# A change to a kernel

A Trainium2 kernel in Tile. Each change is traced through the code before it is run; then its result is given, and at the end why.

## The inputs

From the reference program:

~~~python
D_MODEL = 1024
BATCH = 1
SEQ = 1024
DEPTH = 1
CHUNK = 64
D_MIX = D_MODEL
D_HGRN = D_MIX // 2
D_CONV = D_MIX - D_HGRN
HGRN_HEAD_DIM = 128
HGRN_HEADS = D_HGRN // HGRN_HEAD_DIM
CONV_WIDTH = 3
CONV_GROUPS = 8
EPS = 1e-6
IN_COLS = 4 * D_HGRN + 4 * D_CONV
kernel_name = "hgrn2_shortconv_parallel_hybrid"
_drawn_inputs = setup_inputs
def setup_inputs(seed: int = 0) -> dict:
    key = jax.random.key(seed)
    ks = jax.random.split(key, 9)
    f32 = jnp.float32
    x = jax.random.normal(ks[0], (BATCH, SEQ, D_MODEL), f32)
    norm_gain = 1.0 + 0.02 * jax.random.normal(ks[1], (DEPTH, D_MODEL), f32)
    w_in = jax.random.normal(ks[2], (DEPTH, D_MODEL, IN_COLS), f32) * D_MODEL ** -0.5
    lb_logits = 1.0 + 0.1 * jax.random.normal(ks[3], (DEPTH + 1, D_HGRN), f32)
    conv_w = jax.random.normal(ks[4], (DEPTH, CONV_WIDTH, D_CONV), f32) * CONV_WIDTH ** -0.5
    hgrn_norm_gain = 1.0 + 0.02 * jax.random.normal(ks[5], (DEPTH, D_HGRN), f32)
    conv_norm_gain = 1.0 + 0.02 * jax.random.normal(ks[6], (DEPTH, D_CONV), f32)
    w_out = jax.random.normal(ks[7], (DEPTH, D_MIX, D_MODEL), f32) * D_MIX ** -0.5
    final_norm_gain = 1.0 + 0.02 * jax.random.normal(ks[8], (D_MODEL,), f32)
    return {"x": x, "norm_gain": norm_gain, "w_in": w_in, "lb_logits": lb_logits,
            "conv_w": conv_w, "hgrn_norm_gain": hgrn_norm_gain,
            "conv_norm_gain": conv_norm_gain, "w_out": w_out,
            "final_norm_gain": final_norm_gain}
def setup_inputs(seed=0):
    import zlib
    import numpy as np
    out = dict(_drawn_inputs(seed))
    spreads = {}
    factors = {}
    for name, (base, spread) in spreads.items():
        noise = np.random.default_rng([zlib.crc32(name.encode()), seed]).standard_normal(out[name].shape)
        drawn = base * np.exp(spread * noise) if base else spread * noise
        out[name] = __import__('jax').numpy.asarray(drawn.astype(out[name].dtype))
    for name, factor in factors.items():
        out[name] = (out[name] * factor).astype(out[name].dtype)
    return out
~~~

## The kernel

This version passes the check below.

~~~python
import heapq
from contextlib import ExitStack
import concourse.bass as bass
import concourse.tile as tile
from concourse import mybir
from concourse.masks import make_identity
from concourse._compat import with_exitstack
F32 = mybir.dt.float32
F32R = mybir.dt.float32r
I32 = mybir.dt.int32
AF = mybir.ActivationFunctionType
ALU = mybir.AluOpType
PSUM = bass.MemoryType.PSUM
P = 128
D = 1024
S = 1024
NK = D // P
NT = S // P
W = 512
NH = 4
CH = 64
EPS = 1e-6
NWARM = 8
STEP = 18
NLAG = 40
AHEAD = 200
TLAG = 6
C_NG, C_HLB, C_CW, C_CG, C_HG = 0, 8, 16, 28, 32
NCOL = 36
A11, A12, A22, S1, S2, S3, S4 = range(7)
OPERAND = {"M1": (A11, "B11"), "M2": (A12, "B21"), "M3": (S4, "B22"), "M4": (A22, "T4"), "M5": (S1, "T1"),
           "M6": (S2, "T2"), "M7": (S3, "T3")}
ORDER = ["M1", "M5", "M2", "M6", "M3", "M4", "M7"]
ORDER0 = ["M1", "M2", "M5", "M4", "M6", "M3", "M7"]
class Stream:
    def __init__(self, nc):
        self.T, self.n, self.heap, self.seq = nc.tensor, 0, [], 0
    def mm(self, *args, **kw):
        self.T.matmul(*args, **kw)
        self.n += 1
        if self.heap and self.heap[0][0] <= self.n:
            heapq.heappop(self.heap)[2]()
    def later(self, delay, fn):
        heapq.heappush(self.heap, (self.n + delay, self.seq, fn))
        self.seq += 1
    def flush(self):
        while self.heap:
            heapq.heappop(self.heap)[2]()
@with_exitstack
def hybrid_block(ctx: ExitStack, tc: tile.TileContext, xT, x, wv, wpair, wout, cols, fgain, out):
    nc = tc.nc
    A, V, G, T = nc.scalar, nc.vector, nc.gpsimd, nc.tensor
    const = ctx.enter_context(tc.tile_pool(name="const", bufs=1))
    hip = ctx.enter_context(tc.tile_pool(name="hip", bufs=5))
    lop = ctx.enter_context(tc.tile_pool(name="lop", bufs=5))
    rawp = ctx.enter_context(tc.tile_pool(name="rawp", bufs=4))
    tpool = ctx.enter_context(tc.tile_pool(name="tpool", bufs=3))
    tmp = ctx.enter_context(tc.tile_pool(name="tmp", bufs=8))
    qk = ctx.enter_context(tc.tile_pool(name="qk", bufs=2))
    sm = ctx.enter_context(tc.tile_pool(name="sm", bufs=2))
    dram = ctx.enter_context(tc.tile_pool(name="dram", bufs=2, space=bass.MemoryType.DRAM))
    psa = ctx.enter_context(tc.tile_pool(name="psa", bufs=1, space=PSUM))
    psb = ctx.enter_context(tc.tile_pool(name="psb", bufs=4, space=PSUM))
    ctx.enter_context(tc.manual_schedule(engines={mybir.EngineType.PE, mybir.EngineType.SP}))
    pe = Stream(nc)
    BUFS = {"tmp": 8, "keep": 4, "cn": 3}
    def t512(name, tag="tmp"):
        return tmp.tile([P, W], F32, tag=tag, name=name, bufs=BUFS[tag])
    def bank_a(i, name):
        return psa.tile([P, W], F32, tag=f"ps{i}", name=name)
    def f32(ap):
        return ap.bitcast(F32)
    XH = const.tile([P, 7, 4, W], F32R, name="XH")
    XL = const.tile([P, 7, 4, W], F32R, name="XL")
    rst = const.tile([P, NT], F32, name="rst")
    vo = const.tile([P, NT, W], F32, name="vo")
    mb = const.tile([P, 4, S], F32, name="mb")
    col = const.tile([P, NCOL], F32, name="col")
    epsc = const.tile([P, 1], F32, name="epsc")
    ones = const.tile([P, 1], F32, name="ones")
    zeros = const.tile([P, 1], F32, name="zeros")
    ident = const.tile([P, P], F32, name="ident")
    pa = [bank_a(t, f"pv{t}") for t in range(4)]
    V.memset(zeros, 0.0)
    V.memset(epsc, EPS)
    V.memset(ones, 1.0)
    for _ in range(NWARM):
        T.matmul(pa[3][:, :P], zeros.to_broadcast([P, P]), zeros.to_broadcast([P, P]), start=True, stop=True)
    make_identity(nc, ident)
    x0 = {}
    def x_at(hf, k):
        return x0[k] if hf == 0 else mb[:, k % 4, (k // 4) * W:(k // 4 + 1) * W]
    def v_parts(hf, k):
        b = ((S2, S1), (S3, S4))[hf][k // 4]
        return XH[:, b, k % 4, :], XL[:, b, k % 4, :]
    wvs = {}
    def split(hi, lo, src, eng=V):
        A.copy(hi, src)
        eng.tensor_tensor(lo, src, f32(hi), op=ALU.subtract)
    def load_wv(k):
        if k < 4:
            hi, lo = XH[:, A22, k, :], XL[:, A22, k, :]
        else:
            hi = hip.tile([P, W], F32R, tag="hi", name=f"wvh{k}")
            lo = lop.tile([P, W], F32R, tag="lo", name=f"wvl{k}")
        raw = rawp.tile([P, W], F32, tag="raw", name=f"wv{k}")
        nc.sync.dma_start(raw, wv[k])
        split(hi, lo, raw)
        wvs[k] = hi, lo
    sqacc = []
    V_ORDER = [range(NK), [4, 5, 6, 7, 0, 1, 2, 3]]
    def load_x(hf, k):
        if hf == 0:
            x0[k] = t512(f"x0_{k}")
        at = x_at(hf, k)
        hi, lo = v_parts(hf, k)
        g = col[:, C_NG + k:C_NG + k + 1]
        nc.sync.dma_start(at, xT[k, :, hf * W:(hf + 1) * W])
        if hf == 0 and k == 0:
            nc.sync.dma_start(col, cols)
        A.activation(hi, at, AF.Copy, scale=g)
        V.scalar_tensor_tensor(lo, at, g, f32(hi), op0=ALU.mult, op1=ALU.subtract)
        if hf == 1:
            i = V_ORDER[1].index(k)
            sq = t512(f"sx{k}", "cn" if i < 3 else "keep") if i < 7 else qk.tile([P, W], F32, tag="kh", name="sx")
            with tc.high_priority(AHEAD):
                A.activation(sq, at, AF.Square)
                if i == 0:
                    sqacc.append(sq)
                else:
                    G.tensor_tensor(sqacc[0], sqacc[0], sq, op=ALU.add)
    ssx = const.tile([P, 4], F32, name="ssx")
    def row_sum(t):
        xr = vo[:, 2 * t:2 * t + 2, :]
        nc.sync.dma_start(xr, x[t * P:(t + 1) * P, :].rearrange("p (a c) -> p a c", c=W))
        A.activation(xr, xr, AF.Square, accum_out=ssx[:, t:t + 1])
    def stats(hf):
        src = ssx
        if hf == 1:
            src = psb.tile([P, 4], F32, tag="ps", name="pst")
            for t in range(4):
                T.matmul(src[:, t:t + 1], sqacc[0][:, t * P:(t + 1) * P], ones, start=True, stop=True)
        r = rst[:, 4 * hf:4 * hf + 4]
        with tc.high_priority(AHEAD):
            A.activation(r, src, AF.Sqrt, bias=epsc, scale=1.0 / D)
            V.reciprocal(r, r)
    def normalise(hf):
        pr = psb.tile([P, W], F32, tag="ps", name=f"pr{hf}")
        for t in range(4):
            T.transpose(pr[:, t * P:(t + 1) * P], rst[:, 4 * hf + t:4 * hf + t + 1].to_broadcast([P, P]), ident)
        for k in (0, 4, 1, 5, 2, 6, 3, 7):
            at = x_at(hf, k)
            with tc.high_priority(AHEAD):
                V.scalar_tensor_tensor(at, at, col[:, C_NG + k:C_NG + k + 1], pr, op0=ALU.mult, op1=ALU.mult)
    def split_a(b, eng, ks=range(4)):
        for k in ks:
            at = x_at(*{A11: (0, k), A12: (0, k + 4), A22: (1, k + 4)}[b])
            split(XH[:, b, k, :], XL[:, b, k, :], at, eng)
    SUMS = {S3: ((0, 0), (0, 0), (1, 0), ALU.subtract), S1: ((1, 0), (1, 0), (1, 4), ALU.add),
            S2: ((1, 4), (1, 4), (0, 0), ALU.subtract), S4: ((0, 4), (0, 4), (1, 4), ALU.subtract)}
    def x_sum(which, k, eng):
        (h0, k0), (h1, k1), (h2, k2), op = SUMS[which]
        eng.tensor_tensor(x_at(h0, k + k0), x_at(h1, k + k1), x_at(h2, k + k2), op=op)
    def split_sum(which, k):
        h0, k0 = SUMS[which][0]
        split(XH[:, which, k, :], XL[:, which, k, :], x_at(h0, k + k0))
    def v_mms(hf, tiles, k):
        xh, xl = v_parts(hf, k)
        wh, wl = wvs[k]
        for t, p_ in enumerate(tiles):
            c = slice(t * P, (t + 1) * P)
            pe.mm(p_, xh[:, c], wh, start=(k == V_ORDER[hf][0]), stop=False)
            pe.mm(p_, xh[:, c], wl, start=False, stop=False)
            pe.mm(p_, xl[:, c], wh, start=False, stop=(k == V_ORDER[hf][-1]))
    def v_out(hf, tiles):
        for t, p_ in enumerate(tiles):
            with tc.high_priority(AHEAD):
                A.activation(vo[:, 4 * hf + t, :], p_, AF.Copy, scale=rst[:, 4 * hf + t:4 * hf + t + 1])
    pe.later(7 * 12 + 6, lambda: normalise(0))
    for k in range(NK):
        load_wv(k)
        load_x(0, k)
        if 2 <= k < 6:
            row_sum(k - 2)
        if k == NK - 1:
            stats(0)
        v_mms(0, pa, k)
    for k in V_ORDER[1]:
        load_x(1, k)
    pe.later(34, lambda: stats(1))
    pe.later(47, lambda: normalise(1))
    pb = [psb.tile([P, W], F32, tag="ps", name=f"pv{t}") for t in range(4, 7)]
    mask = const.tile([P, P], F32, name="mask")
    G.memset(mask, 1.0)
    G.affine_select(out=mask, in_=mask, pattern=[[1, P]], compare_op=ALU.is_ge, fill=0.0, base=0,
                    channel_multiplier=-1)
    bones = const.tile([P, 2], F32, name="bones")
    G.memset(bones, 0.0)
    G.memset(bones[0:64, 0:1], 1.0 / 64)
    G.memset(bones[64:128, 1:2], 1.0 / 64)
    NS = 3
    scbuf = [const.tile([P, P], F32, name=f"sc{i}") for i in range(NS)]
    for s_ in scbuf:
        G.memset(s_, 0.0)
    lbt = const.tile([P, 4, NH], F32, name="lbt")
    l0, l1 = col[:, C_HLB:C_HLB + NH], col[:, C_HLB + NH:C_HLB + 2 * NH]
    V.tensor_tensor(lbt[:, 0], l0, l1, op=ALU.max)
    V.tensor_tensor(lbt[:, 1], l0, lbt[:, 0], op=ALU.subtract)
    V.tensor_tensor(lbt[:, 2], l1, lbt[:, 0], op=ALU.subtract)
    ex = const.tile([P, 2, NH], F32, name="ex")
    A.activation(ex, lbt[:, 1:3], AF.Exp)
    V.tensor_tensor(lbt[:, 3], ex[:, 0], ex[:, 1], op=ALU.add)
    V.reciprocal(lbt[:, 3], lbt[:, 3])
    lb = const.tile([P, NH], F32, name="lb")
    V.tensor_tensor(lb, ex[:, 0], lbt[:, 3], op=ALU.mult)
    oml = const.tile([P, NH], F32, name="oml")
    V.tensor_scalar(oml, lb, -1.0, 1.0, op0=ALU.mult, op1=ALU.add)
    noml = const.tile([P, NH], F32, name="noml")
    V.tensor_scalar(noml, oml, -1.0, None, op0=ALU.mult)
    npair = wpair.shape[0]
    wops = {}
    def prep(n):
        b = {}
        for name, i in (("b11", 0), ("b12", 1), ("b21", 3), ("b22", 2)):
            b[name] = rawp.tile([P, W], F32, tag="raw", name=f"{name}_{n}")
            nc.sync.dma_start(b[name], wpair[n, i])
        ops = {}
        def part(name, src):
            hi = hip.tile([P, W], F32R, tag="hi", name=f"h{name}_{n}")
            lo = lop.tile([P, W], F32R, tag="lo", name=f"l{name}_{n}")
            split(hi, lo, src)
            ops[name] = hi, lo
        def diff(name, a, b_, eng):
            t = tpool.tile([P, W], F32, tag="t", name=f"{name}_{n}")
            eng.tensor_tensor(t, a, b_, op=ALU.subtract)
            return t
        t = {}
        def operand(name):
            if name not in t:
                t[name] = {
                    "T1": lambda: diff("t1", b["b12"], b["b11"], G),
                    "T2": lambda: diff("t2", b["b22"], operand("T1"), V),
                    "T3": lambda: diff("t3", b["b22"], b["b12"], V),
                    "T4": lambda: diff("t4", b["b21"], operand("T2"), G),
                }.get(name, lambda: b[name.lower()])()
            return t[name]
        for step in ORDER0 if n == 0 else ORDER:
            part(OPERAND[step][1], operand(OPERAND[step][1]))
        wops[n] = ops
    def product(ps, a, w, first):
        wh_, wl_ = w
        more = {} if first else {"skip_group_check": True}
        for k in range(4):
            c = slice(k * P, (k + 1) * P)
            pe.mm(ps, wh_[:, c], XH[:, a, k, :], start=(first and k == 0), stop=False, **more)
            pe.mm(ps, wh_[:, c], XL[:, a, k, :], start=False, stop=False, **more)
            pe.mm(ps, wl_[:, c], XH[:, a, k, :], start=False, stop=(k == 3), **more)
    free = [1, 2, 3, 0]
    def pair(n, c11, c12, c22, c21, mid=None):
        ops = wops.pop(n)
        ib, id_, ia, ie = free
        free[:] = [ia, id_, ie, ib]
        def keep(name, ps):
            t = t512(f"{name}_{n}", "keep")
            with tc.high_priority(AHEAD):
                A.copy(t, ps)
            return t
        banks = {key: bank_a(i, f"p{key}_{n}") for key, i in (("b", ib), ("d", id_), ("a", ia), ("e", ie))}
        kept = {}
        for i, step in enumerate(ORDER0 if n == 0 else ORDER):
            key, first, name = {"M1": ("b", True, "m1"), "M2": ("a", True, None), "M3": ("d", False, None),
                                "M4": ("e", True, "m4"), "M5": ("d", True, "m5"), "M6": ("b", False, "u2"),
                                "M7": ("b", False, None)}[step]
            ps = banks[key]
            product(ps, OPERAND[step][0], ops[OPERAND[step][1]], first)
            if name is not None:
                kept[name] = keep(name, ps)
            if step == "M2":
                c11(ps, kept["m1"])
            elif step == "M3":
                c12(ps, kept["u2"])
            elif step == "M7":
                c22(ps, kept["m5"])
                c21(ps, kept["m4"])
            if i == 2 and n + 1 < npair:
                prep(n + 1)
            if step == "M6" and mid is not None:
                mid()
    def add(out_, ps, t):
        V.tensor_tensor(out_, ps, t, op=ALU.add)
    def head(h, n):
        gates = [None, None]
        gts = sm.tile([P, NT, 2], F32, tag="gt", name=f"gt{h}")
        qhs = [qk.tile([P, W], F32, tag="qh", name=f"qh{h}_{hf}") for hf in range(2)]
        lbc, omc, nomc = lb[:, h:h + 1], oml[:, h:h + 1], noml[:, h:h + 1]
        def forget(hf):
            def on(ps, t):
                nm = f"{h}_{hf}"
                s_ = t512(f"f{nm}")
                add(s_, ps, t)
                A.activation(s_, s_, AF.Sigmoid)
                kh = qk.tile([P, W], F32, tag="kh", name=f"kh{nm}")
                A.activation(kh, s_, AF.Identity, scale=nomc, bias=omc)
                A.activation(s_, s_, AF.Identity, scale=omc, bias=lbc)
                e = t512(f"e{nm}")
                for c0 in range(0, W, CH):
                    V.tensor_tensor_scan(e[:, c0:c0 + CH], s_[:, c0:c0 + CH], zeros.to_broadcast([P, CH]), 1.0, op0=ALU.mult,
                                         op1=ALU.add)
                ei = t512(f"ei{nm}")
                for c0 in range(0, W, W // 4):
                    V.reciprocal(ei[:, c0:c0 + W // 4], e[:, c0:c0 + W // 4])
                ev = e.rearrange("p (a b c) -> p a b c", b=2, c=CH)
                eiv = ei.rearrange("p (a b c) -> p a b c", b=2, c=CH)
                gt = gts[:, 4 * hf:4 * hf + 4]
                A.copy(gt, ev[:, :, :, CH - 1])
                G.tensor_tensor(kh, kh, ei, op=ALU.mult)
                khv = kh.rearrange("p (a b c) -> p a b c", b=2, c=CH)
                G.tensor_tensor(khv[:, :, 0, :], khv[:, :, 0, :], gt[:, :, 0:1].to_broadcast([P, 4, CH]), op=ALU.mult)
                G.tensor_tensor(ev[:, :, 0, :], ev[:, :, 0, :], eiv[:, :, 0, CH - 1:CH].to_broadcast([P, 4, CH]),
                                op=ALU.mult)
                gates[hf] = kh, e
            return on
        def query(hf):
            def on(ps, t):
                add(qhs[hf], ps, t)
            return on
        pair(n, forget(0), query(0), query(1), forget(1))
        for hf in range(2):
            V.tensor_tensor(qhs[hf], qhs[hf], gates[hf][1], op=ALU.mult)
        gg = sm.tile([P, NT - 1], F32, tag="gg", name=f"gg{h}")
        V.tensor_tensor(gg, gts[:, 0:NT - 1, 1], gts[:, 1:NT, 0], op=ALU.mult)
        kts, states, decayed = {}, {}, {}
        def scores(pr):
            hf, a = divmod(pr, 4)
            n_ = f"{h}_{pr}"
            kp, qp = gates[hf][0][:, a * P:(a + 1) * P], qhs[hf][:, a * P:(a + 1) * P]
            psc = psb.tile([P, 2, P], F32, tag="ps", name=f"psc{n_}")
            T.matmul(psc[:, 0], kp, qp, start=True, stop=True)
            T.transpose(psc[:, 1], kp, ident)
            kts[pr] = sm.tile([P, P], F32, tag="kt", name=f"kt{n_}", bufs=3)
            with tc.high_priority(AHEAD):
                A.copy(kts[pr], psc[:, 1])
                V.copy_predicated(scbuf[(h * NT + pr) % NS], mask.bitcast(I32), psc[:, 0])
        def combine(pr):
            hf, a = divmod(pr, 4)
            n_ = f"{h}_{pr}"
            qp = qhs[hf][:, a * P:(a + 1) * P]
            vp = vo[:, pr, h * P:(h + 1) * P]
            sc, state = scbuf[(h * NT + pr) % NS], states.get(pr)
            po = psb.tile([P, 2, P], F32, tag="ps", name=f"po{n_}")
            if pr < NT - 1:
                T.matmul(po[:, 1], kts[pr], vp, start=True, stop=True)
            if state is not None:
                T.matmul(po[:, 0], qp, state, start=True, stop=False)
            T.matmul(po[:, 0], sc, vp, start=(state is None), stop=True)
            if pr < NT - 1:
                st = sm.tile([P, P], F32, tag="state", name=f"st{n_}")
                g = gg[:, pr:pr + 1]
                with tc.high_priority(AHEAD):
                    if state is None:
                        V.tensor_scalar(st, po[:, 1], g, None, op0=ALU.mult)
                    else:
                        V.scalar_tensor_tensor(st, po[:, 1], g, decayed[pr], op0=ALU.mult, op1=ALU.add)
                states[pr + 1] = st
                if pr < NT - 2:
                    decayed[pr + 1] = sm.tile([P, P], F32, tag="dec", name=f"dec{n_}")
                    A.activation(decayed[pr + 1], st, AF.Copy, scale=gg[:, pr + 1:pr + 2])
            A.copy(vp, po[:, 0])
            sq = sm.tile([P, P], F32, tag="sq", name=f"sq{n_}", bufs=1)
            A.activation(sq, po[:, 0], AF.Square, accum_out=ssa[:, h, pr:pr + 1])
            if pr < NT - 1:
                pe.later(STEP if pr else STEP + 8, lambda: combine(pr + 1))
                if pr < NT - 2:
                    pe.later(1, lambda: scores(pr + 2))
            else:
                head_norm(h)
        pe.later(20, lambda: scores(0))
        pe.later(30, lambda: scores(1))
        pe.later(50, lambda: combine(0))
    ssa = const.tile([P, NH, NT], F32, name="ssa")
    def head_norm(h):
        s = ssa[:, h, :]
        A.activation(s, s, AF.Sqrt, bias=epsc, scale=1.0 / P)
        V.reciprocal(s, s)
        for hf in range(2):
            ov = vo[:, 4 * hf:4 * hf + 4, h * P:(h + 1) * P]
            G.tensor_tensor(ov, ov, s[:, 4 * hf:4 * hf + 4].unsqueeze(2).to_broadcast([P, 4, P]), op=ALU.mult)
    def conv_y(j, hf):
        return mb[:, j, hf * W:(hf + 1) * W]
    def conv_in(j, n):
        cw = [col[:, C_CW + 3 * j + i:C_CW + 3 * j + i + 1] for i in range(3)]
        us = [t512(f"us{j}_{hf}") for hf in range(2)]
        def conv(hf):
            y, cu = conv_y(j, hf), us[hf]
            A.activation(y, cu, AF.Copy, scale=cw[2])
            for i in (1, 2):
                V.scalar_tensor_tensor(y[:, i:], cu[:, :W - i], cw[2 - i], y[:, i:], op0=ALU.mult, op1=ALU.add)
                if hf == 1:
                    V.scalar_tensor_tensor(y[:, :i], us[0][:, W - i:], cw[2 - i], y[:, :i], op0=ALU.mult, op1=ALU.add)
        c1 = t512(f"c{j}_1")
        def on_c0(ps, t):
            c0 = t512(f"c{j}_0")
            add(c0, ps, t)
            V.tensor_tensor(us[0], us[0], c0, op=ALU.mult)
            conv(0)
        def on_u1(ps, t):
            add(us[1], ps, t)
            V.tensor_tensor(us[1], us[1], c1, op=ALU.mult)
        pair(n, lambda ps, t: add(us[0], ps, t), on_c0, lambda ps, t: add(c1, ps, t), on_u1)
        conv(1)
    def conv_out(j, n):
        cg = col[:, C_CG + j:C_CG + j + 1]
        def norm(hf, sq):
            pss = psb.tile([P, 2, 4], F32, tag="ps", name=f"pss{j}_{hf}")
            for t in range(4):
                T.matmul(pss[:, :, t], sq[:, t * P:(t + 1) * P], bones, start=True, stop=True)
            r2 = sm.tile([P, 2, 4], F32, tag="r2", name=f"r2{j}_{hf}")
            A.activation(r2, pss, AF.Sqrt, bias=epsc, scale=1.0)
            V.reciprocal(r2, r2)
            rows = dram.tile([2, 4, P], F32, tag="rows", name=f"rows{j}_{hf}")
            nc.sync.dma_start(rows.rearrange("g t p -> p (g t)"), r2.rearrange("p g t -> p (g t)"))
            rs2 = t512(f"rs2{j}_{hf}", "cn")
            for g in range(2):
                nc.sync.dma_start(rs2[g * 64:(g + 1) * 64, :],
                                  rows[g].rearrange("t p -> (t p)").partition_broadcast(64))
            y = conv_y(j, hf)
            V.scalar_tensor_tensor(y, y, cg, rs2, op0=ALU.mult, op1=ALU.mult)
        def on_b(hf):
            def on(ps, t):
                nm = f"{j}_{hf}"
                y = conv_y(j, hf)
                b = t512(f"b{nm}", "cn")
                add(b, ps, t)
                V.tensor_tensor(y, y, b, op=ALU.mult)
                A.activation(b, y, AF.Square)
                pe.later(NLAG, lambda: norm(hf, b))
            return on
        def on_z(hf):
            def on(ps, t):
                nm = f"{j}_{hf}"
                y = conv_y(j, hf)
                z = t512(f"z{nm}")
                add(z, ps, t)
                sg = t512(f"sg{nm}")
                A.activation(sg, z, AF.Sigmoid)
                G.tensor_tensor(z, z, sg, op=ALU.mult)
                zs[hf] = z
                if hf == 0:
                    G.tensor_tensor(y, y, z, op=ALU.mult)
            return on
        zs = [None, None]
        def on_b1(ps, t):
            on_b(1)(ps, t)
            y = conv_y(j, 1)
            G.tensor_tensor(y, y, zs[1], op=ALU.mult)
        pair(n, on_b(0), on_z(0), on_z(1), on_b1)
    place = {4: (A11, 0), 5: (A11, 2), 6: (A12, 0), 7: (A12, 2), 0: (S2, 0), 1: (S2, 2), 2: (S1, 0), 3: (S1, 2)}
    def mixed(part, k, hf):
        b, u = place[k]
        return part[:, b, u + hf, :]
    def conv_split():
        for k in range(4, 8):
            for hf in range(2):
                hi = mixed(XH, k, hf)
                A.copy(hi, conv_y(k - 4, hf))
                V.tensor_tensor(mixed(XL, k, hf), conv_y(k - 4, hf), f32(hi), op=ALU.subtract)
    def gate_a(i, n, mid=None):
        todo = []
        def on(j, hf):
            def on_(ps, t):
                z = t512(f"za{j}_{hf}")
                sg = qk.tile([P, W], F32, tag="kh", name=f"sga{j}_{hf}")
                add(z, ps, t)
                A.activation(sg, z, AF.Sigmoid)
                G.tensor_tensor(z, z, sg, op=ALU.mult)
                def channels():
                    pt = psb.tile([P, W], F32, tag="ps", name=f"pt{j}_{hf}")
                    for t_ in range(4):
                        T.transpose(pt[:, t_ * P:(t_ + 1) * P], vo[:, 4 * hf + t_, j * P:(j + 1) * P], ident)
                    V.scalar_tensor_tensor(z, pt, col[:, C_HG + j:C_HG + j + 1], z, op0=ALU.mult, op1=ALU.mult)
                    todo.append((j, hf, z))
                pe.later(1, channels)
            return on_
        pair(n, on(2 * i, 0), on(2 * i + 1, 0), on(2 * i + 1, 1), on(2 * i, 1), mid)
        return todo
    def a_split(todo):
        for j, hf, z in todo:
            hi = mixed(XH, j, hf)
            A.copy(hi, z)
            V.tensor_tensor(mixed(XL, j, hf), z, f32(hi), op=ALU.subtract)
    p7 = bank_a(0, "pv7")
    v_out(0, pa)
    tiles = pb + [p7]
    for i, k in enumerate(V_ORDER[1]):
        v_mms(1, tiles, k)
        if i == 0:
            prep(0)
            split_a(A11, V)
        if i == 2:
            split_a(A12, G)
        if i == 3:
            for k_ in range(4):
                x_sum(S3, k_, V)
                x_sum(S1, k_, V)
                split_sum(S1, k_)
        if i >= 4:
            split_a(A22, G, [k])
    v_out(1, tiles)
    for k in range(4):
        x_sum(S2, k, V)
        split_sum(S2, k)
        x_sum(S4, k, G)
        split_sum(S4, k)
    for k in range(4):
        split_sum(S3, k)
    wo = {}
    OUT_ORDER = [4, 5, 6, 7, 0, 1, 2, 3]
    def load_out(n, k):
        i = OUT_ORDER.index(k)
        if n == 1:
            hi, lo = [part[:, (S3, A22)[i // 4], i % 4, :] for part in (XH, XL)]
        elif i >= 5:
            hi, lo = [part[:, S4, i - 5, :] for part in (XH, XL)]
        else:
            hi = hip.tile([P, W], F32R, tag="hi", name=f"woh{k}")
            lo = lop.tile([P, W], F32R, tag="lo", name=f"wol{k}")
        raw = rawp.tile([P, W], F32, tag="raw", name=f"wo{n}_{k}")
        nc.sync.dma_start(raw, wout[n, k])
        split(hi, lo, raw)
        wo[n, k] = hi, lo
    for h in range(NH):
        head(h, 3 * h)
        conv_in(h, 3 * h + 1)
        conv_out(h, 3 * h + 2)
    first = gate_a(0, 12)
    def mid():
        conv_split()
        a_split(first)
        for k in OUT_ORDER[:5]:
            load_out(0, k)
    second = gate_a(1, 13, mid)
    for k in OUT_ORDER[5:]:
        load_out(0, k)
    ssr = const.tile([P, 2, NT], F32, name="ssr")
    rf = const.tile([P, NT], F32, name="rf")
    groups = [[0, 1]] + [[t] for t in range(2, NT)]
    jobs = [(0, g) for g in groups] + [(1, [t]) for t in range(NT)]
    xres, r0, r1 = {}, {}, {}
    ssl = const.tile([P, 1], F32, name="ssl")
    def out_mms(ps, slots, n, ks, c0=0, c1=W):
        for k in ks:
            hi, lo = wo[n, k]
            wh, wl = hi[:, c0:c1], lo[:, c0:c1]
            for p_, t in zip(ps, slots):
                p_ = p_[:, c0:c1]
                c = slice(t % 4 * P, (t % 4 + 1) * P)
                xh, xl = mixed(XH, k, t // 4)[:, c], mixed(XL, k, t // 4)[:, c]
                pe.mm(p_, xh, wh, start=(k == OUT_ORDER[0]), stop=False)
                pe.mm(p_, xh, wl, start=False, stop=False)
                pe.mm(p_, xl, wh, start=False, stop=(k == OUT_ORDER[-1]))
    def residual(i):
        if i < len(jobs):
            n, g = jobs[i]
            for t in g:
                xres[n, t] = t512(f"xo{n}_{t}")
                nc.sync.dma_start(xres[n, t], x[t * P:(t + 1) * P, n * W:(n + 1) * W])
    residual(0)
    residual(1)
    gf = [tpool.tile([P, W], F32, tag="t", name=f"gf{n}") for n in range(2)]
    for n in range(2):
        nc.sync.dma_start(gf[n], fgain[n * W:(n + 1) * W].partition_broadcast(P))
    for i, (n, g) in enumerate(jobs):
        last = i == len(jobs) - 1
        for c0, c1 in [(0, W // 2), (W // 2, W)] if last else [(0, W)]:
            ps = []
            for t in g:
                ps.append(bank_a(free[0], f"po{n}_{t}_{c0}"))
                free.append(free.pop(0))
            if i == 0:
                out_mms(ps, g, n, OUT_ORDER[:6])
                pe.flush()
                a_split(second)
                for k in range(NK):
                    load_out(1, OUT_ORDER[k])
                out_mms(ps, g, n, OUT_ORDER[6:])
            else:
                out_mms(ps, g, n, OUT_ORDER, c0, c1)
            for t, po in zip(g, ps):
                xr = xres[n, t]
                if c0 == 0:
                    if n == 0:
                        r0[t] = vo[:, t, :]
                    else:
                        r1[t] = t512(f"r1_{t}")
                r = (r0 if n == 0 else r1)[t][:, c0:c1]
                V.tensor_tensor(r, po[:, c0:c1], xr[:, c0:c1], op=ALU.add)
                A.activation(xr[:, c0:c1], r, AF.Square, accum_out=ssr[:, n, t:t + 1] if c0 == 0 else ssl)
                if n == 0:
                    G.tensor_tensor(r, r, gf[0], op=ALU.mult)
                elif last:
                    V.tensor_tensor(r, r, gf[1][:, c0:c1], op=ALU.mult)
        residual(i + 2)
        if n == 0:
            continue
        t = g[0]
        rc, ot = rf[:, t:t + 1], out[t * P:(t + 1) * P, :]
        y0, y1 = t512(f"y0_{t}", "keep"), t512(f"y1_{t}", "keep")
        V.tensor_tensor(rc, ssr[:, 0, t:t + 1], ssr[:, 1, t:t + 1], op=ALU.add)
        if last:
            V.tensor_scalar(rc, rc, 1.0 / D, EPS, op0=ALU.mult, op1=ALU.add)
            A.activation(rc, ssl, AF.Sqrt, bias=rc, scale=1.0 / D)
            V.reciprocal(rc, rc)
            V.tensor_scalar(y0, r0[t], rc, None, op0=ALU.mult)
            nc.sync.dma_start(ot[:, :W], y0)
            A.activation(y1[:, :W // 2], r1[t][:, :W // 2], AF.Copy, scale=rc)
            V.tensor_scalar(y1[:, W // 2:], r1[t][:, W // 2:], rc, None, op0=ALU.mult)
            nc.sync.dma_start(ot[:, W:], y1)
        else:
            A.activation(rc, rc, AF.Sqrt, bias=epsc, scale=1.0 / D)
            V.reciprocal(rc, rc)
            V.scalar_tensor_tensor(y1, r1[t], rc, gf[1], op0=ALU.mult, op1=ALU.mult)
            A.activation(y0, r0[t], AF.Copy, scale=rc)
            nc.sync.dma_start(ot[:, :W], y0)
            nc.sync.dma_start(ot[:, W:], y1)
    pe.flush()
_OUT_SHAPE = (1, S, D)
def _pack(inputs):
    import numpy as np
    x = np.asarray(inputs["x"])[0]
    w = np.asarray(inputs["w_in"])[0]
    wo = np.asarray(inputs["w_out"])[0]
    def blocks(c0, c1):
        def one(half, c):
            return w[half * W:(half + 1) * W, c:c + P].reshape(4, P, P).transpose(1, 0, 2).reshape(P, W)
        return np.stack([one(0, c0), one(0, c1), one(1, c1), one(1, c0)])
    pairs = []
    for h in range(NH):
        pairs.append((W + h * P, h * P))
        pairs.append((4 * W + h * P, 6 * W + h * P))
        pairs.append((5 * W + h * P, 7 * W + h * P))
    pairs += [(3 * W, 3 * W + P), (3 * W + 2 * P, 3 * W + 3 * P)]
    lb = np.asarray(inputs["lb_logits"]).reshape(2, NH, P).transpose(2, 0, 1).reshape(P, 2 * NH)
    cw = np.asarray(inputs["conv_w"])[0].reshape(3, 4, P).transpose(2, 1, 0).reshape(P, 12)
    ng = np.asarray(inputs["norm_gain"])[0].reshape(NK, P).T
    cg = np.asarray(inputs["conv_norm_gain"])[0].reshape(4, P).T
    hg = np.asarray(inputs["hgrn_norm_gain"])[0].reshape(4, P).T
    c = np.ascontiguousarray
    return {
        "xT": c(x.T.reshape(NK, P, S)),
        "x": c(x),
        "wv": c(w[:, 2 * W:3 * W].reshape(NK, P, W)),
        "wpair": c(np.stack([blocks(*p) for p in pairs])),
        "wout": c(np.stack([wo[:, :W].reshape(NK, P, W), wo[:, W:].reshape(NK, P, W)])),
        "cols": c(np.concatenate([ng, lb, cw, cg, hg], axis=1)),
        "fgain": c(np.asarray(inputs["final_norm_gain"])),
    }
def kernel(**inputs):
    import concourse.bacc as bacc
    from concourse.bass_utils import run_bass_kernel_spmd
    arrays = _pack(inputs)
    nc = bacc.Bacc("TRN2", target_bir_lowering=False, num_devices=1, dynamic_dma_scratch_size=256)
    args = [nc.dram_tensor(k, a.shape, mybir.dt.from_np(a.dtype), kind="ExternalInput").ap()
            for k, a in arrays.items()]
    out = nc.dram_tensor("out", (S, D), F32, kind="ExternalOutput").ap()
    with tile.TileContext(nc, schedule_with_timeline_sim=True) as tc:
        hybrid_block(tc, *args, out)
    r = run_bass_kernel_spmd(nc, [arrays], core_ids=[0])
    return r.results[0]["out"].reshape(_OUT_SHAPE)
~~~

## The check

Each version is built for the chip and then run in the instruction-level simulator with its race detector on. The run must end, and the outputs must be finite and agree with the reference within bounds. A version can fail by a data race, a semaphore race, a deadlock, NaN or inf, wrong values, a read of memory that it has not written, or a refusal by the build. The simulator fills memory that was never written with NaN and refuses most reads of bytes that still belong to an earlier tile. Tile gives a tile its slot at its first write; tiles of one tag take their slots in the order in which the code first writes them, while other ready work may be reordered; a deadlock over slots is found when the kernel is built. The race detector takes semaphore waits and drains, with what follows from them, as order. Queue order serves between TensorE's matmuls and transposes, except in the row-tile case below; on another engine it does not order a compute instruction's write after an earlier compute instruction's read, whatever the distance. It also counts as data races, when nothing orders them, two engines on one PSUM bank and 32-partition quadrant, reads included; two matmuls from different row tiles of one tiling mode into one bank and quadrant; and two Pool instructions in which different Q7 cores both read or both write the same 16 partitions, the cores being counted from each operand's start partition. A wait on an engine's compute instruction covers its earlier compute instructions. Most reads of SBUF or PSUM bytes last written under another tensor's name are refused, padding included.

## Change 1, to the kernel above

~~~diff
--- before.py
+++ after.py
@@ -22,7 +22,7 @@
 EPS = 1e-6
 NWARM = 8
 STEP = 18
-NLAG = 40
+NLAG = 30
 AHEAD = 200
 TLAG = 6
 C_NG, C_HLB, C_CW, C_CG, C_HG = 0, 8, 16, 28, 32
@@ -51,16 +51,16 @@
     nc = tc.nc
     A, V, G, T = nc.scalar, nc.vector, nc.gpsimd, nc.tensor
     const = ctx.enter_context(tc.tile_pool(name="const", bufs=1))
-    hip = ctx.enter_context(tc.tile_pool(name="hip", bufs=5))
-    lop = ctx.enter_context(tc.tile_pool(name="lop", bufs=5))
+    hip = ctx.enter_context(tc.tile_pool(name="hip", bufs=6))
+    lop = ctx.enter_context(tc.tile_pool(name="lop", bufs=6))
     rawp = ctx.enter_context(tc.tile_pool(name="rawp", bufs=4))
-    tpool = ctx.enter_context(tc.tile_pool(name="tpool", bufs=3))
     tmp = ctx.enter_context(tc.tile_pool(name="tmp", bufs=8))
     qk = ctx.enter_context(tc.tile_pool(name="qk", bufs=2))
     sm = ctx.enter_context(tc.tile_pool(name="sm", bufs=2))
     dram = ctx.enter_context(tc.tile_pool(name="dram", bufs=2, space=bass.MemoryType.DRAM))
     psa = ctx.enter_context(tc.tile_pool(name="psa", bufs=1, space=PSUM))
-    psb = ctx.enter_context(tc.tile_pool(name="psb", bufs=4, space=PSUM))
+    psb = ctx.enter_context(tc.tile_pool(name="psb", bufs=2, space=PSUM))
+    pst = ctx.enter_context(tc.tile_pool(name="pst", bufs=2, space=PSUM))
     ctx.enter_context(tc.manual_schedule(engines={mybir.EngineType.PE, mybir.EngineType.SP}))
     pe = Stream(nc)
     BUFS = {"tmp": 8, "keep": 4, "cn": 3}
@@ -107,7 +107,6 @@
         nc.sync.dma_start(raw, wv[k])
         split(hi, lo, raw)
         wvs[k] = hi, lo
-    sqacc = []
     V_ORDER = [range(NK), [4, 5, 6, 7, 0, 1, 2, 3]]
     def load_x(hf, k):
         if hf == 0:
@@ -120,32 +119,26 @@
             nc.sync.dma_start(col, cols)
         A.activation(hi, at, AF.Copy, scale=g)
         V.scalar_tensor_tensor(lo, at, g, f32(hi), op0=ALU.mult, op1=ALU.subtract)
-        if hf == 1:
-            i = V_ORDER[1].index(k)
-            sq = t512(f"sx{k}", "cn" if i < 3 else "keep") if i < 7 else qk.tile([P, W], F32, tag="kh", name="sx")
-            with tc.high_priority(AHEAD):
-                A.activation(sq, at, AF.Square)
-                if i == 0:
-                    sqacc.append(sq)
-                else:
-                    G.tensor_tensor(sqacc[0], sqacc[0], sq, op=ALU.add)
-    ssx = const.tile([P, 4], F32, name="ssx")
+    ssx = const.tile([P, 2, 4], F32, name="ssx")
+    ssy = const.tile([P, 4], F32, name="ssy")
     def row_sum(t):
         xr = vo[:, 2 * t:2 * t + 2, :]
         nc.sync.dma_start(xr, x[t * P:(t + 1) * P, :].rearrange("p (a c) -> p a c", c=W))
-        A.activation(xr, xr, AF.Square, accum_out=ssx[:, t:t + 1])
+        A.activation(xr, xr, AF.Square, accum_out=ssx[:, 0, t:t + 1])
+    def half_row_sum(i):
+        t, a = divmod(i, 2)
+        xr = t512(f"xr{i}", "keep" if i < 4 else "cn") if i < 7 else qk.tile([P, W], F32, tag="kh", name="xr7")
+        nc.sync.dma_start(xr, x[(4 + t) * P:(5 + t) * P, a * W:(a + 1) * W])
+        A.activation(xr, xr, AF.Square, accum_out=(ssy if a else ssx[:, 1])[:, t:t + 1])
     def stats(hf):
-        src = ssx
-        if hf == 1:
-            src = psb.tile([P, 4], F32, tag="ps", name="pst")
-            for t in range(4):
-                T.matmul(src[:, t:t + 1], sqacc[0][:, t * P:(t + 1) * P], ones, start=True, stop=True)
         r = rst[:, 4 * hf:4 * hf + 4]
         with tc.high_priority(AHEAD):
-            A.activation(r, src, AF.Sqrt, bias=epsc, scale=1.0 / D)
+            if hf == 1:
+                V.tensor_tensor(ssx[:, 1], ssx[:, 1], ssy, op=ALU.add)
+            A.activation(r, ssx[:, hf], AF.Sqrt, bias=epsc, scale=1.0 / D)
             V.reciprocal(r, r)
     def normalise(hf):
-        pr = psb.tile([P, W], F32, tag="ps", name=f"pr{hf}")
+        pr = pst.tile([P, W], F32, tag="t", name=f"pr{hf}")
         for t in range(4):
             T.transpose(pr[:, t * P:(t + 1) * P], rst[:, 4 * hf + t:4 * hf + t + 1].to_broadcast([P, P]), ident)
         for k in (0, 4, 1, 5, 2, 6, 3, 7):
@@ -185,11 +178,14 @@
         if k == NK - 1:
             stats(0)
         v_mms(0, pa, k)
-    for k in V_ORDER[1]:
+    for i, k in enumerate(V_ORDER[1]):
         load_x(1, k)
-    pe.later(34, lambda: stats(1))
-    pe.later(47, lambda: normalise(1))
-    pb = [psb.tile([P, W], F32, tag="ps", name=f"pv{t}") for t in range(4, 7)]
+        if 1 <= i < 5:
+            half_row_sum(2 * i - 2)
+            half_row_sum(2 * i - 1)
+    stats(1)
+    pe.later(24, lambda: normalise(1))
+    pb = [psb.tile([P, W], F32, tag="ps", name=f"pv{t}") for t in range(4, 6)]
     mask = const.tile([P, P], F32, name="mask")
     G.memset(mask, 1.0)
     G.affine_select(out=mask, in_=mask, pattern=[[1, P]], compare_op=ALU.is_ge, fill=0.0, base=0,
@@ -230,18 +226,18 @@
             lo = lop.tile([P, W], F32R, tag="lo", name=f"l{name}_{n}")
             split(hi, lo, src)
             ops[name] = hi, lo
-        def diff(name, a, b_, eng):
-            t = tpool.tile([P, W], F32, tag="t", name=f"{name}_{n}")
-            eng.tensor_tensor(t, a, b_, op=ALU.subtract)
+        def diff(name, a, b_):
+            t = pst.tile([P, W], F32, tag="t", name=f"{name}_{n}")
+            V.tensor_tensor(t, a, b_, op=ALU.subtract)
             return t
         t = {}
         def operand(name):
             if name not in t:
                 t[name] = {
-                    "T1": lambda: diff("t1", b["b12"], b["b11"], G),
-                    "T2": lambda: diff("t2", b["b22"], operand("T1"), V),
-                    "T3": lambda: diff("t3", b["b22"], b["b12"], V),
-                    "T4": lambda: diff("t4", b["b21"], operand("T2"), G),
+                    "T1": lambda: diff("t1", b["b12"], b["b11"]),
+                    "T2": lambda: diff("t2", b["b22"], operand("T1")),
+                    "T3": lambda: diff("t3", b["b22"], b["b12"]),
+                    "T4": lambda: diff("t4", b["b21"], operand("T2")),
                 }.get(name, lambda: b[name.lower()])()
             return t[name]
         for step in ORDER0 if n == 0 else ORDER:
@@ -255,7 +251,7 @@
             pe.mm(ps, wh_[:, c], XH[:, a, k, :], start=(first and k == 0), stop=False, **more)
             pe.mm(ps, wh_[:, c], XL[:, a, k, :], start=False, stop=False, **more)
             pe.mm(ps, wl_[:, c], XH[:, a, k, :], start=False, stop=(k == 3), **more)
-    free = [1, 2, 3, 0]
+    free = [2, 0, 3, 1]
     def pair(n, c11, c12, c22, c21, mid=None):
         ops = wops.pop(n)
         ib, id_, ia, ie = free
@@ -411,20 +407,33 @@
     def conv_out(j, n):
         cg = col[:, C_CG + j:C_CG + j + 1]
         def norm(hf, sq):
-            pss = psb.tile([P, 2, 4], F32, tag="ps", name=f"pss{j}_{hf}")
+            nm = f"{j}_{hf}"
+            pss = psb.tile([P, 2, 4], F32, tag="ps", name=f"pss{nm}")
             for t in range(4):
                 T.matmul(pss[:, :, t], sq[:, t * P:(t + 1) * P], bones, start=True, stop=True)
-            r2 = sm.tile([P, 2, 4], F32, tag="r2", name=f"r2{j}_{hf}")
+            r2 = sm.tile([P, 2, 4], F32, tag="r2", name=f"r2{nm}")
             A.activation(r2, pss, AF.Sqrt, bias=epsc, scale=1.0)
             V.reciprocal(r2, r2)
-            rows = dram.tile([2, 4, P], F32, tag="rows", name=f"rows{j}_{hf}")
-            nc.sync.dma_start(rows.rearrange("g t p -> p (g t)"), r2.rearrange("p g t -> p (g t)"))
-            rs2 = t512(f"rs2{j}_{hf}", "cn")
-            for g in range(2):
-                nc.sync.dma_start(rs2[g * 64:(g + 1) * 64, :],
-                                  rows[g].rearrange("t p -> (t p)").partition_broadcast(64))
-            y = conv_y(j, hf)
-            V.scalar_tensor_tensor(y, y, cg, rs2, op0=ALU.mult, op1=ALU.mult)
+            def to_rows():
+                prr = psb.tile([2 * 4, P], F32, tag="ps", name=f"prr{nm}")
+                T.transpose(prr, r2.rearrange("p g t -> p (g t)"), ident)
+                rr = sm.tile([2 * 4, P], F32, tag="rr", name=f"rr{nm}", bufs=1)
+                A.copy(rr, prr)
+                pe.later(8, lambda: store(rr))
+            def store(rr):
+                rows = dram.tile([2 * 4, P], F32, tag="rows", name=f"rows{nm}")
+                nc.sync.dma_start(rows, rr)
+                pe.later(16, lambda: load(rows))
+            def load(rows):
+                rs2 = t512(f"rs2{nm}", "cn")
+                for g in range(2):
+                    nc.sync.dma_start(rs2[g * 64:(g + 1) * 64, :],
+                                      rows[g * 4:(g + 1) * 4].rearrange("t p -> (t p)").partition_broadcast(64))
+                pe.later(16, lambda: scale(rs2))
+            def scale(rs2):
+                y = conv_y(j, hf)
+                V.scalar_tensor_tensor(y, y, cg, rs2, op0=ALU.mult, op1=ALU.mult)
+            pe.later(14, to_rows)
         def on_b(hf):
             def on(ps, t):
                 nm = f"{j}_{hf}"
@@ -474,7 +483,7 @@
                 A.activation(sg, z, AF.Sigmoid)
                 G.tensor_tensor(z, z, sg, op=ALU.mult)
                 def channels():
-                    pt = psb.tile([P, W], F32, tag="ps", name=f"pt{j}_{hf}")
+                    pt = pst.tile([P, W], F32, tag="t", name=f"pt{j}_{hf}")
                     for t_ in range(4):
                         T.transpose(pt[:, t_ * P:(t_ + 1) * P], vo[:, 4 * hf + t_, j * P:(j + 1) * P], ident)
                     V.scalar_tensor_tensor(z, pt, col[:, C_HG + j:C_HG + j + 1], z, op0=ALU.mult, op1=ALU.mult)
@@ -488,9 +497,8 @@
             hi = mixed(XH, j, hf)
             A.copy(hi, z)
             V.tensor_tensor(mixed(XL, j, hf), z, f32(hi), op=ALU.subtract)
-    p7 = bank_a(0, "pv7")
     v_out(0, pa)
-    tiles = pb + [p7]
+    tiles = pb + [bank_a(0, "pv6"), bank_a(1, "pv7")]
     for i, k in enumerate(V_ORDER[1]):
         v_mms(1, tiles, k)
         if i == 0:
@@ -509,7 +517,7 @@
     for k in range(4):
         x_sum(S2, k, V)
         split_sum(S2, k)
-        x_sum(S4, k, G)
+        x_sum(S4, k, V)
         split_sum(S4, k)
     for k in range(4):
         split_sum(S3, k)
@@ -566,7 +574,7 @@
                 nc.sync.dma_start(xres[n, t], x[t * P:(t + 1) * P, n * W:(n + 1) * W])
     residual(0)
     residual(1)
-    gf = [tpool.tile([P, W], F32, tag="t", name=f"gf{n}") for n in range(2)]
+    gf = [qk.tile([P, W], F32, tag="qh", name=f"gf{n}") for n in range(2)]
     for n in range(2):
         nc.sync.dma_start(gf[n], fgain[n * W:(n + 1) * W].partition_broadcast(P))
     for i, (n, g) in enumerate(jobs):
~~~

### Trace

1. The hunks in order.
- `NLAG` 40 to 30.
- `hip`/`lop` go from 5 to 6 slots and `tpool` goes. `psb` drops from 4 to 2 banks, and a new PSUM pool `pst` has 2.
- `sqacc` and the squares in `load_x` go. `half_row_sum`, `ssx[P,2,4]` and `ssy` come. `stats(1)` uses no matmul.
- `normalise` puts `pr` in `pst` tag `"t"`.
- `normalise(1)` is queued with delay 24, and `pb` has two tiles.
- `diff` writes T1..T4 to `pst` tag `"t"` on VectorE.
- `free` becomes `[2, 0, 3, 1]`.
- `norm` is split into `to_rows`, `store`, `load`, `scale`, with `prr` in `psb` and a new `rr`.
- `channels` puts `pt` in `pst` tag `"t"`.
- v tiles 6 and 7 use banks 0 and 1, S4 sums move to VectorE, and `gf` goes to `qk` tag `"qh"`.

2. Space. PSUM is four `ps{i}` tags at one bank each, plus 2 and 2, which is 8 banks: full, not over. In SBUF, hip and lop add 2 x 2 KiB, tpool frees 6 KiB, and `rr` and `ssx`/`ssy` add under 1 KiB. The total shrinks.

3. Are the new PSUM operands legal? `V.tensor_tensor(t, a, b_, op=ALU.subtract)` writes fp32, four bytes. T1 and T3 read two SBUF raws. T2 reads b22 from SBUF and T1 from PSUM. T4 reads b21 from SBUF and T2 from PSUM. The Trainium skill's PSUM page permits at most one PSUM tensor input to a VectorE instruction, and each has at most one. `split` reads one PSUM source against `hi` in SBUF. No Pool instruction touches these tiles, since `diff` lost its `eng` argument. Closed.

4. New row sums. `half_row_sum(i)` runs for i = 0..7: (0,1), (2,3), (4,5), (6,7). t is 0..3 and a is 0 or 1, so the rows are 512..1023 and both column halves. Slots are "keep" x4, "cn" x3 and one "kh". `ssx[:, 1]` gets all four columns from a=0 and `ssy` all four from a=1, before `stats(1)` adds them. These are the sums the removed matmuls gave. Closed.

5. Tag `"t"` of `pst` now mixes VectorE tiles and TensorE tiles, while TensorE is under `manual_schedule` and keeps code order. Can a transpose wait for a slot whose holder waits for a later matmul? First the code order of the tag's first writes.
- `pr0`: `pe.later(7 * 12 + 6, ...)` fires at n = 90.
- The first pass ends at n = 8 x 12 = 96. The warm-up matmuls use `T.matmul` and do not count.
- `pe.later(24, lambda: normalise(1))` is queued at n = 96, so it is due at 120.
- Second pass, i = 0 (k = 4): 4 tiles x 3 = 12 matmuls, n = 108. Then `prep(0)` is written.
- i = 1 (k = 5): n reaches 120 on its last matmul and `normalise(1)` fires there, before any matmul of i = 2.

So the tag's order is pr0, the tiles of `prep(0)`, pr1.

6. Order within `prep(0)`. ORDER0 is M1, M2, M5, M4, M6, M3, M7, so the parts are B11, B21, T1, T4, T2, B22, T3. Evaluating T4 calls `operand("T2")` first, so the first writes in `pst` are T1, T2, T4, T3. Their hip/lop splits come in the order B11, B21, T1, T4, T2, B22, T3.

7. Hip slots at that moment. `load_wv` uses hip for k = 4..7 only, four slots; k < 4 lives in `XH[:, A22, ...]`. These four are read again by `v_mms(1, tiles, k)` through `wh, wl = wvs[k]`, so each is released only by the second-pass matmuls of its k, in order 4, 5, 6, 7. Six slots less four leaves two.
- B11 and B21 take the two free slots. They are released only in pair 0.
- T1's split takes wv4's slot, after i = 0.
- T4's split takes wv5's slot, after i = 1.
- T2's split needs wv6's slot, after i = 2.
- B22 needs wv7's slot, after i = 3.
- T3 needs B11's slot, after M1 of pair 0.

8. The two `pst` slots. After pr0 is released, T1 and T2 take them. T1 is released after its split and after T2 is computed. T4 takes that slot and is released after its split, which needs i = 1 only. T3 comes next in the tag and takes T4's slot. T3 then holds it until its own split, which needs pair 0. T2 holds the other slot until its split, which needs the matmuls of i = 2.

9. pr1 is next. Its `T.transpose(pr[:, t * P:(t + 1) * P], ...)` needs T2's slot or T3's slot. T2's release needs the k = 6 matmuls, and those follow the transposes in TensorE's fixed order. T3's release needs still later matmuls. The cycle is: transposes of pr1, slot of T2, split of T2, hip slot of wv6, matmuls of i = 2, transposes of pr1.

10. Can reordering escape it? VectorE and ScalarE work may move, but first writes of one tag keep code order, so pr1 cannot take a slot ahead of T3. The split of T2 is fifth in hip after the four wv tiles, so it cannot take a slot before a third release. Only wv4 and wv5 release before pr1. `AHEAD` priority covers `stats(1)` and the scaling, not this slot. In the old code pr1 drew from `psb`, which no operand split held, so the cycle is new.

11. Does the same shape recur? In pair 12, `c11` after M2 queues `pe.later(1, channels)`, then `prep(13)` is written, and the first matmul of M6 fires `channels`. The tag order is T1, T2, T4, T3 of 13, then pt. Hip holds M6, M3, M4, M7 operands of pair 12, leaving two slots for B11 and T1 of 13. T2's split needs M6 and M3 finished, and T4's split needs M6, M3, M4 and M7 finished. pt's transposes stand before the second matmul of M6. This is a second cycle, independent of the first.

12. Remaining places.
- `free` is a permutation of 0..3; pair 0 gets b=2, d=0, a=3, e=1. It names existing tags.
- `prr` is [8, P] from a [P, 8] input, the right shape. `rows[g * 4:(g + 1) * 4]` matches the (g t) order.
- The last `scale` is due 30+14+8+16+16 = 84 matmuls after pair 11, and `conv_split` comes after M6 of pair 13, later than that. Tile also orders the accesses to `mb` in code order.
- `gf` takes `"qh"` slots whose last readers are the `combine` calls of head 3. The last is due 50 + 26 + 6 x 18 = 184 matmuls after pair 9, inside pair 12, well before `gf`. Closed.

13. Weighing. Operand legality, space, row sums and the row-norm chain close. The slot cycle at `normalise(1)` is met first and holds on every order the slot rules permit; the one at `channels` repeats it. The forecast is a deadlock over slots of `pst` tag `"t"`, found while the kernel is built.

Verdict before the run: it deadlocks (chance of passing: 4 in 100).

### Result

The version deadlocked.

~~~text
DeadlockException: Deadlock detected!
Tile hT2_0_441 (needed by I-443, InstTensorCopy from kernel.py::98) is waiting for a slot of tag 'hi' of pool 'hip' (bufs=6); all of that tag's slots are held by hB11_0_419, hB21_0_423, hT1_0_429, hT4_0_437, wvh6_253, wvh7_275.
Tile pr1_475 (needed by I-476, InstMatmult from kernel.py::143) is waiting for a slot of tag 't' of pool 'pst' (bufs=2); all of that tag's slots are held by t2_0_433, t3_0_449.
Tile b22_1_705 (needed by I-706, InstDMACopy from kernel.py::222) is waiting for a slot of tag 'raw' of pool 'rawp' (bufs=4); all of that tag's slots are held by b11_1_699, b12_1_701, b21_1_703, b22_0_417.
If the tiles on a line above must be live at the same time, raise bufs= for their tag or give some of them another tag.
  line 673, in kernel: with tile.TileContext(nc, schedule_with_timeline_sim=True) as tc:
~~~

## Trying a fix

Steps 8 and 9 found this fault: `pr1` waits for tag "t" of `pst`, held by `t2_0` and `t3_0`, while `hT2_0` waits in `hip` behind `wvh6`. Step 11 gives the same slip for `channels`. A repair must free both sets of transposes from operand tiles.

~~~diff
--- before.py
+++ after.py
@@ -185,5 +185,5 @@
             half_row_sum(2 * i - 1)
     stats(1)
-    pe.later(24, lambda: normalise(1))
+    pe.later(12, lambda: normalise(1))
     pb = [psb.tile([P, W], F32, tag="ps", name=f"pv{t}") for t in range(4, 6)]
     mask = const.tile([P, P], F32, name="mask")
@@ -484,5 +484,5 @@
                 G.tensor_tensor(z, z, sg, op=ALU.mult)
                 def channels():
-                    pt = pst.tile([P, W], F32, tag="t", name=f"pt{j}_{hf}")
+                    pt = psb.tile([P, W], F32, tag="ps", name=f"pt{j}_{hf}")
                     for t_ in range(4):
                         T.transpose(pt[:, t_ * P:(t_ + 1) * P], vo[:, 4 * hf + t_, j * P:(j + 1) * P], ident)
~~~

With delay 12, `normalise(1)` fires at n = 108, inside `v_mms` and before `prep(0)`, so `pr0` and `pr1` take the two `pst` slots first and need no operand. `pt` joins `psc`, `po`, `pss` and `prr` in `psb`, whose holders are released by work that waits for no later matmul; `pv4` and `pv5` are gone by then. PSUM stays at 8 banks. The remaining risk is a hidden wait among two `psb` slots, `rr` and the raw loads on the SP queue; it looks small. Chance of passing: 87 in 100.

The patched version passed the check.

The run confirms that the kernel builds and passes with both edits; the patched version was not run on a chip. The patch cures the fault for the check. In its code order TensorE reaches the `pr1` transposes, and their wait for `stats(1)`, 12 matmuls sooner, and `pt` shares two `psb` banks. No run tested either hunk alone. By the code, moving `prep(0)` behind `normalise(1)` would also mend the first cycle.

## Why change 1 failed

The stated rule decides the case: the tiles of one tag are first written in code order, and `manual_schedule` keeps TensorE in code order too. A transpose must therefore find a slot without the help of a matmul written after it. The earlier kernel kept to this, because `pr1` and `pt` drew from `psb` and the T tiles from `tpool`, so an operand waiting for a `hip` slot never held a bank that a transpose needed.

On a chip. The build stops while the instructions are being ordered, so no program exists and nothing reaches a chip.

The trace in hindsight. The forecast was right. Steps 5 to 9 decided it: the tag order with `pr1` after `prep(0)`, and the `hip` count in which T2 needs the third release. The holders in the message bear both out. Its third line, on `b22_1`, follows from the same cycle: `b22_0` must still be split into `hB22_0`, which comes after `hT2_0` in `hip`. Step 11's second cycle follows from the code but was not seen in a run, since the build stopped at the first. The patched version has neither: `pr1` is written before the T tiles, and `pt` comes from `psb`. Its pass also bears out what steps 2 to 4 and 12 closed.

To carry over. When tiles written by a fixed-order engine are moved into a tag shared with tiles waiting on another pool, write out the tag's first-write order and check that each tile of the fixed-order engine can get a slot without a release that needs a later instruction of that engine. A holder that does need one is harmless while enough other slots come free.
